# A change to a kernel

A Trainium2 kernel in raw Bass. Each change is traced through the code before it is run; then its result is given, and at the end why.

## The inputs

From the reference program:

~~~python
D_MODEL = 1024
BATCH = 1
SEQ = 512
DEPTH = 1
DEC_BATCH = 8
DEC_SEQ = 4
PAST_LEN = 4096
PAGE_SIZE = 128
RWKV_HEADS = 8
RWKV_HEAD_DIM = 64
RWKV_WIDTH = RWKV_HEADS * RWKV_HEAD_DIM
LORA_W = 64
LORA_A = 64
LORA_V = 32
LORA_G = 128
RWKV_SPLITS = (RWKV_WIDTH, 2 * RWKV_WIDTH, 3 * RWKV_WIDTH, 3 * RWKV_WIDTH + LORA_W, 3 * RWKV_WIDTH + LORA_W + LORA_A)
RWKV_COLS = 3 * RWKV_WIDTH + LORA_W + LORA_A + LORA_G
GN_EPS = RWKV_HEAD_DIM * 1e-5
CONV_WIDTH = 31
CONV_CH = 512
CONV_BUF = CONV_WIDTH - 1
N_MEM = 256
MEM_HEADS = 4
MEM_HEAD_DIM = 128
MEM_WIDTH = MEM_HEADS * MEM_HEAD_DIM
N_BRANCH = 3
OFF_GLU = RWKV_COLS
OFF_Q = OFF_GLU + 2 * CONV_CH
OFF_GATE = OFF_Q + MEM_WIDTH
IN_COLS = OFF_GATE + N_BRANCH * D_MODEL
N_EXPERTS = 128
TOP_K = 8
D_EXPERT = 256
D_SHARED = 256
ROUTED_SCALE = 2.5
MOE_BLOCK = 64
LN_EPS = 1e-5
ALPHA = (2 * DEPTH) ** 0.25
BETA = (8 * DEPTH) ** -0.25
kernel_name = 'rwkv7_conformer_memattn_moe_deepnorm_step'
~~~

The reference program's inputs, by name, type and shape:

~~~text
x_prompt: float32 [1, 512, 1024]
x_sample: float32 [8, 4, 1024]
state_wkv: float32 [1, 8, 8, 64, 64]
state_shift: float32 [1, 8, 1024]
state_conv: float32 [1, 8, 30, 512]
cache_mem_k: float32 [1, 8, 256, 4, 128]
cache_mem_v: float32 [1, 8, 256, 4, 128]
mem_prompt: float32 [1, 256, 1024]
w_in: float32 [1, 1024, 6400]
w_in_vmix: float32 [0, 1024, 32]
mu_shift: float32 [1, 1792]
mu_vmix: float32 [0, 32]
w0: float32 [1, 512]
w_up: float32 [1, 64, 512]
a0: float32 [1, 512]
a_up: float32 [1, 64, 512]
v0: float32 [0, 512]
v_up: float32 [0, 32, 512]
g_up: float32 [1, 128, 512]
k_k: float32 [1, 512]
k_a: float32 [1, 512]
r_k: float32 [1, 8, 64]
lnx_g: float32 [1, 512]
lnx_b: float32 [1, 512]
w_o_a: float32 [1, 512, 1024]
conv_w: float32 [1, 31, 512]
conv_b: float32 [1, 512]
cn_g: float32 [1, 512]
cn_b: float32 [1, 512]
w_o_b: float32 [1, 512, 1024]
w_mem_kv: float32 [1, 1024, 1024]
w_o_c: float32 [1, 512, 1024]
w_out: float32 [1, 1024, 1024]
ln1_g: float32 [1, 1024]
ln1_b: float32 [1, 1024]
ln2_g: float32 [1, 1024]
ln2_b: float32 [1, 1024]
w_router: float32 [1, 1024, 128]
b_router: float32 [1, 128]
w_e1: float32 [1, 128, 1024, 256]
w_e3: float32 [1, 128, 1024, 256]
w_e2: float32 [1, 128, 256, 1024]
w_s1: float32 [1, 1024, 256]
w_s3: float32 [1, 1024, 256]
w_s2: float32 [1, 256, 1024]
~~~

## The kernel

This version passes the check below. Parts that the changes do not touch are left out, as marked.

~~~python
from contextlib import ExitStack
import concourse.bass as bass
from concourse import mybir
F32 = mybir.dt.float32
U32 = mybir.dt.uint32
I32 = mybir.dt.int32
ALU = mybir.AluOpType
ACT = mybir.ActivationFunctionType
AX = mybir.AxisListType
ds = bass.ds
P = 128
D = 1024
KD = D // P
SEQ, BS, TS = 512, 8, 4
SB = TS + 1
NS = BS * SB
NT = SEQ + NS
HALF = NT // 2
W = 512
KW = W // P
HD = 64
CH = 64
NCH = SEQ // CH
TAPS = 31
BUF = TAPS - 1
NM = 256
MT = NM // P
MH = 4
RW = 3 * W + 64 + 64 + 128
N_RW, N_GLU, N_Q = RW // P, 2 * W // P, W // P
OFF_GLU, OFF_Q = RW, RW + 2 * W
OFF_GATE = OFF_Q + W
NE, TOPK, DE = 128, 8, 256
ALPHA = 2.0 ** 0.25
LN_EPS = 1e-5
GN_EPS = HD * 1e-5
RATE = 0.6065306597126334
ROUTED = 2.5
SLOTS = 64
FAR = 8192.0
TILES = [(i * P, P) for i in range(SEQ // P)] + [(SEQ, NS)]
NTT = len(TILES)
T_GLU, T_RW = 0, N_GLU
T_R, T_K, T_V, T_WA, T_G = T_RW, T_RW + KW, T_RW + 2 * KW, T_RW + 3 * KW, T_RW + 3 * KW + 1
T_Q = T_RW + N_RW
N_PROJ = T_Q + N_Q
PW = NT + 1
V_MU, V_W0, V_A0, V_KK, V_KA, V_RK, V_LG, V_LB, V_CB, V_CG, V_CBB = 0, 14, 18, 22, 26, 30, 34, 38, 42, 46, 50
N_VEC = 54
ARENA = 51976
WEXP = 6 * 1024
O_XT = 0
O_PROJ = O_XT + KD * NT
O_RATE = O_PROJ + N_PROJ * PW
O_AGATE = O_RATE + KW * NT
O_OUTG = O_AGATE + KW * NT
O_KKEY = O_OUTG + KW * NT
O_BKEY = O_KKEY + KW * NT
O_EXT = O_BKEY + KW * NT
O_EXS = O_EXT + KW * (SEQ + BUF)
O_CONV = O_EXS + KW * BS * (TS + BUF)
O_WBUF = O_CONV + KW * NT
O_TMP = O_WBUF + 2 * D
O_TOP = 38400
O_SPREAD = O_TOP + 2 * WEXP - P
assert O_TMP + KW + NT <= O_TOP
OUT_LOAD = 3
OUT_PROJECT = OUT_LOAD + 1 + BS + 2 * MT
OUT_WKV = OUT_PROJECT + 1
OUT_ALL = OUT_WKV + NTT
class Memory:
    def __init__(self, nc, ctx):
        self.nc, self.ctx, self.sems = nc, ctx, {}
        self.arena = self.sb("arena", [P, ARENA])
# ... lines 75 to 89 left out
        self.ps = [ctx.enter_context(nc.psum_tensor(f"bank{i}", [P, 512], F32)) for i in range(8)]
    def sb(self, name, shape, dt=F32):
        return self.ctx.enter_context(self.nc.sbuf_tensor(name, shape, dt))
    def sem(self, name):
        if name not in self.sems:
            self.sems[name] = self.nc.alloc_semaphore(name=name)
        return self.sems[name]
    def recycle(self, names):
        with self.nc.Block() as block:
            @block.gpsimd
            def _(pool):
                for name in names:
                    pool.sem_clear(self.sems[name])
        for name in names:
            self.nc.release_semaphore(self.sems.pop(name))
    def at(self, offset, *shape):
        n = 1
        for s in shape:
            n *= s
        assert offset + n <= ARENA
        v = self.arena[:, offset:offset + n]
        if len(shape) == 2:
            return v.rearrange("p (a b) -> p a b", a=shape[0])
        if len(shape) == 3:
            return v.rearrange("p (a b c) -> p a b c", a=shape[0], b=shape[1])
        if len(shape) == 4:
            return v.rearrange("p (a b c d) -> p a b c d", a=shape[0], b=shape[1], c=shape[2])
        return v
def sample_cols(ap):
    return ap.rearrange("p (b s) -> p b s", s=SB)[:, :, 1:SB]
def stage_load(nc, m, io):
# ... lines 121 to 125 left out
    exs = m.at(O_EXS, KW, BS, TS + BUF)
    ext = m.at(O_EXT, KW, SEQ + BUF)
    proj = m.at(O_PROJ, N_PROJ, PW)
    CR = BS * BUF // 2
# ... lines 130 to 144 left out
    with nc.Block() as block:
        @block.sync
        def _(sp):
            for i in range(NTT - 1):
                sp.dma_start(xtok[:, i, :], io["x_prompt"][0, i * P:(i + 1) * P, :]).then_inc(s_x[i], 16)
            sp.dma_start(xtok[0:NS:SB, NTT - 1, :], io["state_shift"][0]).then_inc(s_x[-1], 16)
            for t in range(TS):
                sp.dma_start(xtok[1 + t:NS:SB, NTT - 1, :], io["x_sample"][:, t, :]).then_inc(s_x[-1], 16)
            for u in range(2):
                sp.dma_start(m.at(O_WBUF, 2, KD, P)[:, u], io["w_in"][0].rearrange("(k p) n -> p k n", p=P)[:, :, OFF_GLU + u * P:OFF_GLU + (u + 1) * P])\
                  .then_inc(m.sem(f"w_in_loaded_{u}"), 16)
        @block.scalar
        def _(act):
            for at, name in ((V_MU, "mu_shift"), (V_W0, "w0"), (V_A0, "a0"), (V_KK, "k_k"), (V_KA, "k_a"),
                             (V_LG, "lnx_g"), (V_LB, "lnx_b"), (V_CB, "conv_b"), (V_CG, "cn_g"), (V_CBB, "cn_b")):
                v = io[name][0].rearrange("(j p) -> j p", p=P)
                act.dma_start(vrows[at:at + v.shape[0], :], v).then_inc(s_v, 16)
            act.dma_start(vrows[V_RK:V_RK + KW, :], io["r_k"][0].rearrange("(j h) n -> j (h n)", h=2)).then_inc(s_v, 16)
            act.dma_start(trows[0:TAPS * KW, :], io["conv_w"][0].rearrange("k (j p) -> (k j) p", p=P)).then_inc(s_v, 16)
            cs = io["state_conv"][0].rearrange("b i c -> (b i) c")
            for r in range(2):
                act.dma_start(crows[0:CR, r, :], cs[r * CR:(r + 1) * CR, :]).then_inc(s_cs, 16)
            act.dma_start(io["out_shift_p"][0], io["x_prompt"][:, SEQ - 1, :]).then_inc(m.sem("outputs_written"), 16)
            act.dma_start(io["out_shift_s"][0], io["x_sample"][:, TS - 1, :]).then_inc(m.sem("outputs_written"), 16)
            act.dma_start(io["out_conv_s"][0][:, 0:BUF - TS, :], io["state_conv"][0][:, TS:BUF, :])\
               .then_inc(m.sem("outputs_written"), 16)
        @block.gpsimd
        def _(pool):
# ... lines 173 to 222 left out
        def _(pe):
            pe.wait_ge(m.sem("identity_ready"), 1)
            for g, (sem, val, n, sources, _) in enumerate(groups):
                pe.wait_ge(sem, val)
                if g >= 8:
                    pe.wait_ge(s_e, g - 7)
                for k, src in enumerate(sources):
                    last = pe.transpose(m.ps[g % 8][:, k * n:(k + 1) * n] if src.shape[1] == P else None,
                                        src, m.ident[0:n, 0:n])
                last.then_inc(s_t, 1)
        @block.vector
        def _(dve):
            for g, (_, _, n, sources, out) in enumerate(groups):
                dve.wait_ge(s_t, g + 1)
                src = m.ps[g % 8][:, 0:n * len(sources)]
                if len(out.shape) == 3:
                    src = src.rearrange("p (k n) -> p k n", n=n)
                if len(out.shape) == 4:
                    src = src.rearrange("p (k b i) -> p k b i", k=KW, b=BS // 2)
                    for j in range(KW):
                        last = dve.tensor_copy(out[:, j], src[:, j])
                    last.then_inc(s_e, 1)
                    continue
                dve.tensor_copy(out, src).then_inc(s_e, 1)
            dve.wait_ge(s_e, len(groups))
            dve.memset(proj[:, :, 0:1], 0.0)
def stage_project(nc, m, io):
    xT, proj = m.at(O_XT, KD, NT), m.at(O_PROJ, N_PROJ, PW)
    ext, exs = m.at(O_EXT, KW, SEQ + BUF), m.at(O_EXS, KW, BS, TS + BUF)
    conv, wbuf, tmp = m.at(O_CONV, KW, NT), m.at(O_WBUF, 2, KD, P), m.at(O_TMP, NT)
    last_rows = m.at(O_TOP, 2, W)
    new_glu = m.at(O_TOP + 2 * W, KW, BS * TS)
    o = O_RATE
    memrow, memT = m.at(o, MT, D), m.at(o + MT * D, KD, NM)
    wkv = [m.at(o + 2 * MT * D + u * 4 * W, 4, W) for u in range(2)]
    kvrow = m.at(o + 2 * MT * D + 8 * W, MT, 2 * W)
    assert 3 * MT * D + 8 * W <= O_EXT - O_RATE
    w_in = io["w_in"][0].rearrange("(k p) n -> p k n", p=P)
    s_w = [m.sem(f"w_in_loaded_{u}") for u in range(2)]
# ... lines 262 to 264 left out
    with nc.Block() as block:
        @block.sync
        def _(sp):
            w_wa, w_g = m.at(O_LORA, W), m.at(O_LORA + W, W)
            sp.dma_start(w_wa[0:64, :], io["w_up"][0]).then_inc(m.sem("lora_weights"), 16)
            sp.dma_start(w_wa[64:128, :], io["a_up"][0]).then_inc(m.sem("lora_weights"), 16)
            sp.dma_start(w_g, io["g_up"][0]).then_inc(m.sem("lora_weights"), 16)
            for t0, tn, col in ((2, N_GLU - 2, OFF_GLU + 2 * P), (T_RW, N_RW, 0), (T_Q, N_Q, OFF_Q)):
                with sp.Fori(0, tn // 2) as i:
                    for u in range(2):
                        sp.wait_ge(s_mm, 2 * i + t0 + u - 1)
                        sp.dma_start(wbuf[:, u], w_in[:, :, ds((2 * i + u) * P + col, P)]).then_inc(s_w[u], 16)
            for t in range(MT):
                sp.dma_start(memrow[:, t, :], io["mem_prompt"][0, t * P:(t + 1) * P, :]).then_inc(m.sem("mem_loaded"), 16)
            w = io["w_mem_kv"][0].rearrange("(k p) n -> p k n", p=P)
            for n in range(4):
                if n >= 2:
                    sp.wait_ge(m.sem("mem_weights_used"), n - 1)
                sp.dma_start(wkv[n % 2], w[:, 4 * (n % 2):4 * (n % 2) + 4, (n // 2) * W:(n // 2 + 1) * W])\
                  .then_inc(m.sem(f"mem_weights_{n % 2}"), 16)
            sp.wait_ge(s_gc, 1)
            sp.dma_start(io["out_conv_p"][0, 0], last_rows[0:BUF, 0, :]).then_inc(m.sem("outputs_written"), 16)
            for b in range(BS):
                sp.dma_start(io["out_conv_s"][0, b, BUF - TS:BUF, :], last_rows[b * TS:(b + 1) * TS, 1, :])\
                  .then_inc(m.sem("outputs_written"), 16)
            sp.wait_ge(m.sem("mem_rows_copied"), 4)
            for t in range(MT):
                for x, name in enumerate(("out_mk", "out_mv")):
                    sp.dma_start(io[name][0, 0, t * P:(t + 1) * P].rearrange("m h d -> m (h d)"),
                                 kvrow[:, t, x * W:(x + 1) * W]).then_inc(m.sem("outputs_written"), 16)
            sp.wait_ge(m.sem("outputs_written"), 16 * OUT_PROJECT)
        @block.tensor
        def _(pe):
            with pe.Fori(0, N_PROJ // 2) as i:
                for u in range(2):
                    pe.wait_ge(s_w[u], 16 * i + 16)
                    pe.wait_ge(s_free, 2 * i + u + 1)
                    for k in range(KD):
                        for h in range(2):
                            mm = pe.matmul(m.ps[2 * u + h][:, 0:HALF], wbuf[:, u, k, :],
                                           xT[:, k, h * HALF:(h + 1) * HALF], start=(k == 0), stop=(k == KD - 1))
                    mm.then_inc(s_mm, 1)
            pe.wait_ge(s_glu, 1)
            for j in range(KW):
                pe.transpose(m.ps[4][0:BUF, j * P:(j + 1) * P], ext[:, j, SEQ:SEQ + BUF], m.ident[:, :])
            for j in range(KW):
                last = pe.transpose(m.ps[5][0:BS * TS, j * P:(j + 1) * P], new_glu[:, j, :], m.ident[:, :])
            last.then_inc(s_gt, 1)
            pe.wait_ge(m.sem("mem_loaded"), 32)
            pe.wait_ge(s_ev, N_PROJ)
            for g in range(4):
                for k in range(4):
                    c = 4 * (g % 2) + k
                    mm = pe.transpose(m.ps[g][:, k * P:(k + 1) * P], memrow[:, g // 2, c * P:(c + 1) * P], m.ident[:, :])
                mm.then_inc(m.sem("mem_turned"), 1)
            pe.wait_ge(m.sem("memT_ready"), 4)
            pe.wait_ge(s_gc, 1)
            for n in range(4):
                pe.wait_ge(m.sem(f"mem_weights_{n % 2}"), 16 * (n // 2 + 1))
                for t in range(MT):
                    for k in range(4):
                        mm = pe.matmul(m.ps[4 + 2 * (n // 2) + t][:, :], memT[:, 4 * (n % 2) + k, t * P:(t + 1) * P],
                                       wkv[n % 2][:, k, :], start=(n % 2 == 0 and k == 0), stop=(n % 2 == 1 and k == 3))
                mm.then_inc(m.sem("mem_weights_used"), 1)
        @block.scalar
        def _(act):
            act.sem_inc(s_free, 2)
            def copy_tiles(first, count, func):
                with act.Fori(0, count // 2) as i:
                    for u in range(2):
                        act.wait_ge(s_mm, 2 * i + first + u + 1)
                        act.activation(proj[:, ds(2 * i + first + u, 1), 1:1 + HALF], m.ps[2 * u][:, 0:HALF], func)
                        act.activation(proj[:, ds(2 * i + first + u, 1), 1 + HALF:PW], m.ps[2 * u + 1][:, 0:HALF], func)\
                           .then_inc(s_ev, 1)
                        act.wait_ge(s_ev, 2 * i + first + u + 1)
                        act.sem_inc(s_free, 1)
            copy_tiles(T_GLU, KW, ACT.Copy)
            copy_tiles(T_GLU + KW, KW, ACT.Sigmoid)
            copy_tiles(T_RW, N_RW + N_Q, ACT.Copy)
            act.wait_ge(s_gt, 1)
            act.activation(last_rows[0:BUF, 0, :], m.ps[4][0:BUF, :], ACT.Copy)
            act.activation(last_rows[0:BS * TS, 1, :], m.ps[5][0:BS * TS, :], ACT.Copy).then_inc(s_gc, 1)
            for g in range(4):
                act.wait_ge(m.sem("mem_turned"), g + 1)
                act.activation(memT[:, 4 * (g % 2):4 * (g % 2) + 4, (g // 2) * P:(g // 2 + 1) * P],
                               m.ps[g][:, :].rearrange("p (k n) -> p k n", k=4), ACT.Copy).then_inc(m.sem("memT_ready"), 1)
            for half in range(2):
                act.wait_ge(m.sem("mem_weights_used"), 2 * half + 2)
                for t in range(MT):
                    act.activation(kvrow[:, t, half * W:(half + 1) * W], m.ps[4 + 2 * half + t][:, :], ACT.Copy)\
                       .then_inc(m.sem("mem_rows_copied"), 1)
# ... lines 356 to 392 left out
O_UP = O_PROJ
O_DOWN = O_PROJ + KW * SEQ
O_BEFORE = O_EXT
SVALS = 6 * HD
O_SV = (O_PROJ + T_WA * PW, O_CONV - 2 * SVALS)
O_SVH = O_SV[0] + 2 * SVALS
O_SY = O_SV[1] - TS * HD // 2
O_SSTATE = O_WBUF + 1024
O_STMP = O_TOP + 2 * WEXP
O_MASKS = O_TOP + 3072
O_STATE = O_WBUF
O_PT = O_TOP + 5120
O_LORA = O_PT + KW * NT + KW * NS
O_PROWS = O_LORA + 2 * W + SEQ
assert O_PROWS + 6 * W <= O_SPREAD
assert O_SY >= O_EXT + KW * NT and O_SSTATE + HD * HD // 2 <= O_TOP
assert O_SVH + (TS + 1) * HD // 2 <= O_PROJ + (T_G + 1) * PW
def stage_prepare(nc, m, io):
    proj = m.at(O_PROJ, N_PROJ, PW)
# ... lines 412 to 414 left out
    up, down, before = m.at(O_UP, KW, SEQ), m.at(O_DOWN, KW, SEQ), m.at(O_BEFORE, KW, NT)
    cum, squares, factor = before, m.at(O_PT, KW, NT), m.at(O_PROWS, KW, NT)
    w_wa, w_g, restart = m.at(O_LORA, W), m.at(O_LORA + W, W), m.at(O_LORA + 2 * W, SEQ)
    one_ka, norm, decay_s = m.at(O_TMP, KW), m.at(O_TMP + KW, NT), m.at(O_PT + KW * NT, KW, NS)
    rows, spread = m.at(O_PROWS, 6, W), m.at(O_SPREAD, P)
    state, masks = m.at(O_STATE, KW, HD), m.at(O_MASKS, 5, HD)
    qri = [m.at(O_TOP + u * 768, KW, 3, HD) for u in range(2)]
    sem = m.sem
    s_lora, s_lc = sem("lora_product"), sem("lora_copied")
# ... lines 424 to 428 left out
        def _(sp):
            for q in range(6):
                sp.wait_ge(sem("sample_rows_copied"), q + 1)
                sp.dma_start(io["sample_vectors"][:, :, q, :].rearrange("h r i -> r h i"),
                             rows[0:NS, q, :].rearrange("r (h i) -> r h i", i=HD)).then_inc(sem("sample_vectors_out"), 16)
        @block.gpsimd
        def _(pool):
            pool.memset(restart, 1.0)
            pool.drain()
            pool.memset(restart[:, 0:SEQ:CH], 0.0).then_inc(sem("restart_ready"), 1)
            pool.drain()
            pool.memset(state, 0.0)
            for u in range(2):
                pool.tensor_copy(qri[u][:, :, 2, :], m.fold[:, :].rearrange("p (o c) -> p o c", o=1).to_broadcast([P, KW, HD]))
            for h in range(2):
                r = slice(h * HD, (h + 1) * HD)
                pool.drain()
                pool.tensor_copy(masks[r, 0, :], m.lower[r, r])
                pool.drain()
                pool.tensor_copy(masks[r, 1:3, :], m.upper[r, :, r])
            pool.drain()
            pool.memset(masks[:, 3:5, :], 1.0)
# ... lines 451 to 502 left out
        def _(act):
            act.activation(proj[0:64, T_WA, 1:PW], proj[0:64, T_WA, 1:PW], ACT.Tanh).then_inc(sem("rate_inputs"), 1)
            for j in range(KW):
                for x, (out, vec) in enumerate(((rate, V_W0), (agate, V_A0))):
                    g = 2 * j + x
                    act.wait_ge(s_lora, g + 1)
                    for h, (a, b) in enumerate(halves):
                        last = act.activation(out[:, j, a:b], m.ps[2 * (g % 4) + h][:, 0:HALF], ACT.Sigmoid,
                                              bias=m.vec[:, vec + j:vec + j + 1])
                    last.then_inc(s_lc, 1)
                if j == 0:
                    act.activation(proj[:, T_G, 1:PW], proj[:, T_G, 1:PW], ACT.Sigmoid).then_inc(sem("outgate_inputs"), 1)
            act.wait_ge(sem("key_sums_read"), 1)
            act.activation(norm, norm, ACT.Sqrt).then_inc(sem("key_roots"), 1)
            for j in range(KW):
                act.wait_ge(s_g, j + 1)
                for h, (a, b) in enumerate(halves):
                    last = act.activation(outg[:, j, a:b], m.ps[2 + 2 * (j % 3) + h][:, 0:HALF], ACT.Copy)
                last.then_inc(s_gc, 1)
            act.wait_ge(sem("rates_cumulated"), 4)
            act.activation(up, cum[:, :, 0:SEQ], ACT.Exp, scale=RATE)
            act.activation(down, cum[:, :, 0:SEQ], ACT.Exp, scale=-RATE)
            act.activation(decay_s, rate[:, :, SEQ:NT], ACT.Exp, scale=-RATE).then_inc(sem("sample_decay"), 1)
            act.wait_ge(sem("rates_before"), 1)
            act.drain()
            act.activation(before[:, :, 0:SEQ], squares[:, :, 0:SEQ], ACT.Exp, scale=-RATE)
            for q in range(6):
                act.wait_ge(sem("sample_rows"), q + 1)
                act.activation(rows[0:NS, q, :], m.ps[q][0:NS, :], ACT.Copy).then_inc(sem("sample_rows_copied"), 1)
        @block.vector
        def _(dve):
            for j in range(KW):
                dve.tensor_scalar(kkey[:, j, :], key[:, j, :], m.vec[:, V_KK + j:V_KK + j + 1], None, ALU.mult)
            dve.tensor_scalar(one_ka, m.vec[:, V_KA:V_KA + KW], -1.0, 1.0, ALU.mult, ALU.add)
            dve.drain()
            dve.tensor_tensor(squares, kkey, kkey, ALU.mult).then_inc(sem("key_squares"), 1)
            dve.wait_ge(sem("restart_ready"), 1)
            for j in range(KW):
                dve.wait_ge(s_lc, 2 * j + 1)
                dve.tensor_tensor_scan(cum[:, j, 0:SEQ], restart, rate[:, j, 0:SEQ], 0.0, ALU.mult, ALU.add)\
                   .then_inc(sem("rates_cumulated"), 1)
                dve.wait_ge(s_lc, 2 * j + 2)
                dve.tensor_scalar(factor[:, j, :], agate[:, j, :], m.vec[:, V_KA + j:V_KA + j + 1], one_ka[:, j:j + 1],
                                  ALU.mult, ALU.add)
                if j == 1:
                    dve.wait_ge(sem("key_sums"), 1)
                    for h, (a, b) in enumerate(halves):
                        last = dve.tensor_scalar(norm[:, a:b], m.ps[h][:, 0:HALF], 1e-24, None, ALU.max)
                    last.then_inc(sem("key_sums_read"), 1)
                dve.drain()
                dve.tensor_tensor(key[:, j, :], key[:, j, :], factor[:, j, :], ALU.mult)
            dve.wait_ge(sem("key_roots"), 1)
            dve.reciprocal(norm, norm).then_inc(sem("key_norms"), 1)
            dve.wait_ge(sem("key_sums"), 1)
            dve.tensor_tensor(squares[:, :, 0:SEQ], cum[:, :, 0:SEQ], rate[:, :, 0:SEQ], ALU.subtract)\
               .then_inc(sem("rates_before"), 1)
            for j in range(KW):
                dve.wait_ge(s_back, j + 1)
                for h, (a, b) in enumerate(halves):
                    last = dve.tensor_tensor(kkey[:, j, a:b], m.ps[(4, 6, 0, 2)[j] + h][:, 0:HALF], kkey[:, j, a:b], ALU.mult)
                last.then_inc(s_kk, 1)
            dve.drain()
            dve.tensor_tensor(factor, rec, key, ALU.mult)
            dve.drain()
            for j in range(KW):
                last = dve.tensor_scalar(factor[:, j, :], factor[:, j, :], m.vec[:, V_RK + j:V_RK + j + 1], None, ALU.mult)
            last.then_inc(sem("bonus_terms"), 1)
            dve.tensor_tensor(bkey, kkey, agate, ALU.mult).then_inc(sem("sample_keys"), 1)
            dve.drain()
            for j in range(KW):
                dve.wait_ge(s_bonus, j + 1)
                for h, (a, b) in enumerate(halves):
                    last = dve.tensor_tensor(agate[:, j, a:b], m.ps[2 * j + h][:, 0:HALF], val[:, j, a:b], ALU.mult)
                last.then_inc(s_bc, 1)
def wkv_programs(m, io):
    proj = m.at(O_PROJ, N_PROJ, PW)
    rec, key, val = (proj[:, t:t + KW, 1:PW] for t in (T_R, T_K, T_V))
    yout = rec
    kkey, bkey = m.at(O_KKEY, KW, NT), m.at(O_BKEY, KW, NT)
    up, down, before = m.at(O_UP, KW, SEQ), m.at(O_DOWN, KW, SEQ), m.at(O_BEFORE, KW, NT)
    o = O_TOP
    qri, o = [m.at(o + u * 768, KW, 3, HD) for u in range(2)], o + 1536
    bvec, o = [m.at(o + u * 256, KW, HD) for u in range(2)], o + 512
    kvec, o = [m.at(o + u * 256, KW, HD) for u in range(2)], o + 512
    vvec, o = [m.at(o + u * 256, KW, HD) for u in range(2)], o + 512
    assert o == O_MASKS
    masks, o = m.at(o, 5, HD), o + 5 * HD
    xs, o = m.at(o, KW, 4, HD), o + 1024
    ys, o = m.at(o, KW, 4, HD), o + 1024
    grown, o = [m.at(o + u * 768, KW, 3, HD) for u in range(2)], o + 1536
    rhs, o = m.at(o, KW, HD), o + 256
    sa, o = m.at(o, KW, HD), o + 256
    assert o <= O_PROWS
    state, sdec = m.at(O_STATE, KW, HD), m.at(O_WBUF + 256, KW, HD)
    sout, o = m.at(o, KW, P), o + KW * P
    assert o <= O_TOP + 8192
    LEVELS = 6
    heads = [slice(h * HD, (h + 1) * HD) for h in range(2)]
    sem = m.sem
    s_bd, s_v = sem("chunk_vectors"), sem("chunk_values")
    s_gram, s_ma, s_mb = sem("gram"), sem("gram_masked"), sem("key_gram_masked")
    s_sq, s_na, s_r = sem("squared"), sem("squared_copied"), sem("inverse_grown")
    s_u, s_un, s_sa, s_sac = sem("rhs_done"), sem("rhs_copied"), sem("sa_done"), sem("sa_copied")
    s_y, s_yc, s_st, s_sd = sem("y_done"), sem("y_copied"), sem("state_product"), sem("state_done")
    def a(p):
        return m.ps[p]
    def b(p):
        return m.ps[KW + p]
    def level_bank(p, lv):
        return (a, b)[lv % 2](p)
    def chunks(eng, body):
        with eng.Fori(0, NCH // 2 - 1) as i:
            for u in range(2):
                body(2 * i + u, u, True)
        body(NCH - 2, 0, True)
        body(NCH - 1, 1, False)
    R32 = HD // 2
    sv2 = [m.at(x, 2, 6, HD) for x in O_SV]
    vh, ssa = m.at(O_SVH, TS, R32), m.at(O_SVH + TS * R32, R32)
    sy, st, stmp = m.at(O_SY, TS, R32), m.at(O_SSTATE, R32, HD), m.at(O_STMP, 8, HD)
    def sync(sp):
        sp.wait_ge(sem("sample_vectors_out"), 96)
        vectors = io["sample_vectors"].rearrange("h (b s) q i -> (h b) (s q i)", s=SB)
        for v in range(2):
            for x in range(2):
                sp.dma_start(sv2[x][64 * v:64 * v + 64].rearrange("p t q i -> p (t q i)"),
                             vectors[:, (1 + 2 * x) * SVALS:(3 + 2 * x) * SVALS]).then_inc(sem("sample_in"), 16)
            for h in range(8):
                sp.dma_start(st[64 * v + 8 * h:64 * v + 8 * h + 8].rearrange("p a b -> p (a b)"),
                             io["state_wkv"][0, :, h, v * R32:(v + 1) * R32, :].rearrange("b v k -> b (v k)"))\
                  .then_inc(sem("sample_in"), 16)
    def gpsimd(pool):
        pool.memset(yout[:, :, SEQ:NT], 0.0)
        def row_sums(out):
            n = HD // 2
            while n > 1:
                pool.tensor_tensor(stmp[:, :, 0:n], stmp[:, :, 0:n], stmp[:, :, n:2 * n], ALU.add)
                pool.drain()
                n //= 2
            pool.tensor_tensor(out, stmp[:, :, 0], stmp[:, :, 1], ALU.add)
        def sample_step(t):
            sv = sv2[t // 2]
            def bk(q_):
                return sv[:, t % 2, q_:q_ + 1, :].to_broadcast([P, 8, HD])
            for g in range(4):
                rows = slice(8 * g, 8 * g + 8)
                s = st[:, rows, :]
                def bv(x):
                    return x.rearrange("p (v o) -> p v o", o=1).to_broadcast([P, 8, HD])
                pool.tensor_tensor(stmp[:], s, bk(4), ALU.mult)
                pool.drain()
                pool.tensor_tensor(s, s, bk(1), ALU.mult)
                row_sums(ssa[:, rows])
                pool.drain()
                pool.tensor_tensor(stmp[:], bk(5), bv(ssa[:, rows]), ALU.mult)
                pool.drain()
                pool.tensor_tensor(s, s, stmp[:], ALU.subtract)
                pool.drain()
                pool.tensor_tensor(stmp[:], bk(2), bv(vh[:, t, rows]), ALU.mult)
                pool.drain()
                pool.tensor_tensor(s, s, stmp[:], ALU.add)
                pool.drain()
                pool.tensor_tensor(stmp[:], s, bk(0), ALU.mult)
                pool.drain()
                row_sums(sy[:, t, rows])
                pool.drain()
        pool.wait_ge(sem("sample_in"), 16 * 20)
        for v in range(2):
            pool.drain()
            for t in range(TS):
                pool.tensor_copy(vh[64 * v:64 * v + 64, t], sv2[t // 2][64 * v:64 * v + 64, t % 2, 3, v * R32:(v + 1) * R32])
        pool.drain()
        for t in range(TS):
            sample_step(t)
        pool.drain()
        pool.sem_inc(sem("sample_steps_done"), 1)
    def tensor(pe):
        def product(out, w, x, **flags):
            for r in heads:
                mm = pe.matmul(out[r], w[r], x[r], **flags)
            return mm
        def chunk(n, u):
            pe.wait_ge(s_bd, n + 1)
            pe.wait_ge(s_v, n + 1)
            for p in range(KW):
                moving = qri[u][:, p].rearrange("p q t -> p (q t)")
                pe.wait_ge(s_sd, 4 * n + p + 1)
                product(a(p)[:, 0:64], qri[u][:, p, 0, :], bvec[u][:, p, :], start=True, stop=True)
                product(a(p)[:, 64:256], bvec[u][:, p, :], moving, start=True, stop=True)
                pe.wait_ge(s_yc, 4 * n + p + 1)
                product(b(p)[:, 0:192], kvec[u][:, p, :], moving, start=True, stop=True)
                product(b(p)[:, 192:256], vvec[u][:, p, :], m.fold[:, :], start=True, stop=True).then_inc(s_gram, 1)
            for lv in range(LEVELS):
                for p in range(KW):
                    out, g = level_bank(p, lv), grown[lv % 2][:, p]
                    if lv == 0:
                        pe.wait_ge(s_ma, 4 * n + p + 1)
                        product(out[:, 64:128], xs[:, p, 0, :], xs[:, p, 1, :], start=True, stop=True)
                        product(out[:, 128:192], xs[:, p, 1, :], xs[:, p, 0, :], start=True, stop=True).then_inc(s_sq, 1)
                        continue
                    if lv == 1:
                        pe.wait_ge(s_mb, 4 * n + p + 1)
                        pe.wait_ge(s_na, 20 * n + p + 1)
                    else:
                        pe.wait_ge(s_r, 20 * n + KW * (lv - 2) + p + 1)
                    cols = 128 if lv < LEVELS - 2 else 64
                    last = product(out[:, 0:cols], g[:, 2, :], g[:, 0:2].rearrange("p q t -> p (q t)")[:, 0:cols],
                                   start=True, stop=True)
                    if lv < LEVELS - 1:
                        last = product(out[:, 128:192], g[:, 1, :], g[:, 2, :], start=True, stop=True)
                    last.then_inc(s_sq, 1)
            for p in range(KW):
                product(a(p)[:, 0:64], qri[u][:, p, 0, :], state[:, p, :], start=True, stop=False)
                product(a(p)[:, 0:64], ys[:, p, 0, :], ys[:, p, 3, :], start=False, stop=True).then_inc(s_u, 1)
            for p in range(KW):
                pe.wait_ge(s_r, 20 * n + KW * (LEVELS - 2) + p + 1)
                pe.wait_ge(s_un, 4 * n + p + 1)
                product(a(p)[:, 64:128], grown[LEVELS % 2][:, p, 0, :], rhs[:, p, :], start=True, stop=True).then_inc(s_sa, 1)
                product(b(p)[:, 0:64], state[:, p, :], qri[u][:, p, 1, :], start=True, stop=False)
                product(b(p)[:, 0:64], ys[:, p, 3, :], ys[:, p, 1, :], start=False, stop=False)
            for p in range(KW):
                pe.wait_ge(s_sac, 4 * n + p + 1)
                product(a(p)[:, 128:192], xs[:, p, 3, :], sa[:, p, :], start=True, stop=False)
                product(a(p)[:, 128:192], ys[:, p, 2, :], ys[:, p, 3, :], start=False, stop=True).then_inc(s_st, 1)
                product(b(p)[:, 0:64], sa[:, p, :], xs[:, p, 2, :], start=False, stop=True).then_inc(s_y, 1)
        for n in range(NCH):
            chunk(n, n % 2)
        pe.wait_ge(s_sd, 4 * NCH + 4)
        pe.wait_ge(s_yc, 4 * NCH + 1)
        for p in range(KW):
            last = pe.transpose(m.ps[KW][0:HD, p * P:(p + 1) * P], state[:, p, :], m.ident[:, :])
        last.then_inc(sem("state_turned"), 1)
    def scalar(act):
        def values(n, u):
            act.activation(vvec[u], val[:, :, ds(n * CH, CH)], ACT.Copy).then_inc(s_v, 1)
        def chunk(n, u, more):
            if more:
                values(n + 1, 1 - u)
            for lv in range(LEVELS - 1):
                for p in range(KW):
                    act.wait_ge(s_sq, 24 * n + KW * lv + p + 1)
                    first = 1 if lv < LEVELS - 2 else 2
                    act.activation(grown[(lv + 1) % 2][:, p, first:3].rearrange("p q t -> p (q t)"),
                                   level_bank(p, lv)[:, first * HD:3 * HD], ACT.Copy).then_inc(s_na, 1)
            for p in range(KW):
                act.wait_ge(s_u, 4 * n + p + 1)
                act.activation(rhs[:, p, :], a(p)[:, 0:64], ACT.Copy, scale=-1.0).then_inc(s_un, 1)
            for p in range(KW):
                act.wait_ge(s_sa, 4 * n + p + 1)
                act.activation(sa[:, p, :], a(p)[:, 64:128], ACT.Copy).then_inc(s_sac, 1)
            for p in range(KW):
                act.wait_ge(s_y, 4 * n + p + 1)
                act.activation(yout[:, p, ds(n * CH, CH)], b(p)[:, 0:64], ACT.Copy).then_inc(s_yc, 1)
        act.sem_inc(s_yc, 4)
        values(0, 0)
        chunks(act, chunk)
        act.wait_ge(sem("state_turned"), 1)
        act.activation(sout[0:HD].rearrange("p a b -> p (a b)"), m.ps[KW][0:HD, :], ACT.Copy).then_inc(sem("state_rows"), 1)
        act.wait_ge(sem("state_rows"), 1)
        act.dma_start(io["out_wkv_p"][0, 0].rearrange("h v k -> v h k"),
                      sout[0:HD].rearrange("p a (b k) -> p (a b) k", k=HD)).then_inc(sem("outputs_written"), 16)
        act.wait_ge(sem("outputs_written"), 16 * OUT_WKV)
    def vector(dve):
        def vectors(n, u):
            cols = ds(n * CH, CH)
            dve.tensor_tensor(qri[u][:, :, 0, :], kkey[:, :, cols], before[:, :, cols], ALU.mult)
            dve.tensor_tensor(bvec[u], bkey[:, :, cols], up[:, :, cols], ALU.mult)
            dve.tensor_tensor(qri[u][:, :, 1, :], rec[:, :, cols], down[:, :, cols], ALU.mult)
            dve.tensor_tensor(kvec[u], key[:, :, cols], up[:, :, cols], ALU.mult).then_inc(s_bd, 1)
        def chunk(n, u, more):
            for p in range(KW):
                dve.wait_ge(s_gram, 4 * n + p + 1)
                dve.tensor_tensor(xs[:, p], a(p)[:, 0:256].rearrange("p (q t) -> p q t", q=4), masks[:, 0:4], ALU.mult)\
                   .then_inc(s_ma, 1)
                dve.drain()
                dve.tensor_tensor(grown[1][:, p, 0, :], m.fold[:, :], xs[:, p, 1, :], ALU.subtract)
                dve.tensor_tensor(ys[:, p], b(p)[:, 0:256].rearrange("p (q t) -> p q t", q=4), masks[:, 1:5], ALU.mult)\
                   .then_inc(s_mb, 1)
            if more:
                vectors(n + 1, 1 - u)
            for lv in range(1, LEVELS):
                for p in range(KW):
                    if lv < LEVELS - 1:
                        dve.wait_ge(s_na, 20 * n + KW * lv + p + 1)
                    else:
                        dve.wait_ge(s_sq, 24 * n + KW * lv + p + 1)
                    dve.tensor_tensor(grown[(lv + 1) % 2][:, p, 0, :], level_bank(p, lv)[:, 0:64],
                                      grown[lv % 2][:, p, 0, :], ALU.add).then_inc(s_r, 1)
            for p in range(KW):
                dve.tensor_scalar(sdec[:, p, :], state[:, p, :], down[:, p, ds(n * CH + CH - 1, 1)], None, ALU.mult)
            dve.drain()
            for p in range(KW):
                dve.wait_ge(s_st, 4 * n + p + 1)
                dve.wait_ge(s_sa, 4 * n + p + 1)
                dve.scalar_tensor_tensor(out=state[:, p, :], in0=a(p)[:, 128:192],
                                         scalar=down[:, p, ds(n * CH + CH - 1, 1)],
                                         in1=sdec[:, p, :], op0=ALU.mult, op1=ALU.add).then_inc(s_sd, 1)
        dve.sem_inc(s_sd, 4)
        vectors(0, 0)
        chunks(dve, chunk)
    return sync, gpsimd, tensor, scalar, vector
WKV_ONLY = ("chunk_vectors", "chunk_values", "gram", "gram_masked", "key_gram_masked", "sample_steps_done", "squared", "squared_copied",
            "inverse_grown", "rhs_done", "rhs_copied", "sa_done", "sa_copied", "y_done", "y_copied", "state_product", "state_done", "state_turned", "state_rows", "lora_product", "lora_copied", "outgate_product", "outgate_copied", "norms_spread", "keys_normed", "bonus_sums",
            "bonus_done", "rate_inputs", "outgate_inputs", "key_sums_read", "key_roots", "restart_ready", "sample_keys",
            "key_squares", "key_sums", "key_norms", "rates_before", "rates_cumulated", "sample_decay", "sample_rows",
            "sample_rows_copied", "bonus_terms")
O_ATT = O_RATE
def attend_programs(m, io):
    proj = m.at(O_PROJ, N_PROJ, PW)
    q = proj[:, T_Q:T_Q + MH, 1:PW]
    yv = proj[:, T_R:T_R + KW, 1:PW]
    att = m.at(O_ATT, MH, NT)
    vcache = m.at(O_TOP, BS, MT, W)
    kcache = [m.at(O_TOP + 8192 + u * 1024, MT, W) for u in range(2)]
    kcT = [m.at(O_TOP + 10240 + u * 1024, MH, NM) for u in range(2)]
    kvrow = m.at(O_PROJ + T_K * PW, MT, 2 * W)
    assert T_K * PW + MT * D <= T_Q * PW
    o = O_KKEY
    kT, o = m.at(o, MH, NM), o + 1024
    probs, o = m.at(o, 4, NM), o + 1024
    probsT, o = m.at(o, MT, SEQ), o + 1024
    srows, o = m.at(o, BS, P), o + 1024
    assert o <= O_BKEY + KW * NT
    sy, st = m.at(O_SY, TS, HD // 2), m.at(O_SSTATE, HD // 2, HD)
    syrow = m.at(O_EXT, W)
    stats = m.at(O_EXT + KW * NT, 24)
    smax, sneg, ssum, sinv = (m.at(O_EXT + W + x * BS, BS) for x in range(4))
    sprob = m.at(O_PROJ, BS, NM)
    sprobT = m.at(O_PROJ + BS * NM, BS, MT, P)
    assert 2 * BS * NM <= 2 * KW * PW
    WIN = 32
    assert O_EXT + KW * NT + 24 <= O_SY
    SCALE = float(P) ** -0.5
    sem = m.sem
    R32 = HD // 2
    def sync(sp):
        kc = io["cache_mem_k"][0].rearrange("b (t p) h d -> b p t (h d)", p=P)
        vc = io["cache_mem_v"][0].rearrange("b (t p) h d -> b p t (h d)", p=P)
        for b in range(2):
            sp.dma_start(kcache[b], kc[b]).then_inc(sem(f"key_cache_{b}"), 16)
        sp.wait_ge(sem("chunk_vectors"), NCH)
        for t in range(MT):
            for x, name in enumerate(("out_mk", "out_mv")):
                sp.dma_start(kvrow[:, t, x * W:(x + 1) * W],
                             io[name][0, 0, t * P:(t + 1) * P].rearrange("m h d -> m (h d)")).then_inc(sem("mem_rows_loaded"), 16)
        sp.wait_ge(sem("state_done"), 4 * NCH + 4)
        sp.wait_ge(sem("y_copied"), 4 * NCH + 4)
        for b in range(BS):
            sp.dma_start(vcache[:, b], vc[b]).then_inc(sem("value_cache"), 16)
            if b + 2 < BS:
                sp.wait_ge(sem("key_cache_turned"), b + 1)
                sp.dma_start(kcache[b % 2], kc[b + 2]).then_inc(sem(f"key_cache_{b % 2}"), 16)
# ... lines 855 to 875 left out
        pe.wait_ge(sem("state_rows"), 1)
# ... lines 877 to 974 left out
            last.then_inc(sem("scores_read"), 1)
            sample_exp(2 * h)
            key_cacheT(2 * h + 1)
            act.wait_ge(sem("probs_turned"), h + 1)
            for t in range(MT):
                act.activation(probsT[:, t, :], m.ps[4 + t][:, :], ACT.Copy).then_inc(sem("probsT_ready"), 1)
            act.wait_ge(sem("att_done"), h + 1)
            act.activation(att[:, h, 0:SEQ], m.ps[6][:, :], ACT.Copy).then_inc(sem("att_copied"), 1)
            sample_exp(2 * h + 1)
        for g in range(2):
            act.wait_ge(sem("sprob_turned"), g + 1)
            act.activation(sprobT[:, 2 * g:2 * g + 2].rearrange("p b t n -> p (b t n)"), m.ps[2 + g][:, :], ACT.Copy)\
               .then_inc(sem("sprobT_ready"), 1)
        for g in range(2):
            act.wait_ge(sem("sample_att"), g + 1)
            act.activation(srows[:, 4 * g:4 * g + 4, :].rearrange("p b d -> p (b d)"), m.ps[g][:, :], ACT.Copy)\
               .then_inc(sem("sample_att_copied"), 1)
        act.wait_ge(sem("att_zeroed"), 1)
        for g in range(2):
            act.wait_ge(sem("sample_att_turned"), g + 1)
            at = SEQ + 4 * SB * g
            for h in range(MH):
                act.activation(sample_cols(att[:, h, at:at + 4 * SB]),
                               m.ps[6 + g][:, :].rearrange("p (b c) -> p b c", b=4)[:, :, (h + 1) * WIN - TS:(h + 1) * WIN],
                               ACT.Copy)
    def vector(dve):
        def softmax_head(h):
            dve.wait_ge(sem("scores_done"), h + 1)
            for g in range(2):
                dve.tensor_reduce(stats[:, 4 + 2 * g:6 + 2 * g], m.ps[2 + g][:, :].rearrange("p (k n) -> p k n", k=2),
                                  AX.X, ALU.max)
            dve.drain()
            if h >= 1:
                dve.wait_ge(sem("probs_turned"), h)
            dve.tensor_scalar(stats[:, 0:4], stats[:, 4:8], -SCALE, None, ALU.mult).then_inc(sem("maxima"), 1)
        def normalise_head(h):
            dve.wait_ge(sem("scores_read"), h + 1)
            dve.reciprocal(stats[:, 12:16], stats[:, 8:12])
            dve.drain()
            for i in range(4):
                last = dve.tensor_scalar(probs[:, i, :], probs[:, i, :], stats[:, 12 + i:13 + i], None, ALU.mult)
            last.then_inc(sem("probs_ready"), 1)
        def sample_max(b):
            dve.wait_ge(sem("sample_scores"), b + 1)
            dve.tensor_reduce(smax[:, b:b + 1], m.ps[7][:, (b % 2) * NM:(b % 2 + 1) * NM], AX.X, ALU.max)
            dve.drain()
            dve.tensor_scalar(sneg[:, b:b + 1], smax[:, b:b + 1], -SCALE, None, ALU.mult).then_inc(sem("sample_maxima"), 1)
        def sample_normalise(b):
            dve.wait_ge(sem("sprob_raw"), b + 1)
            dve.reciprocal(sinv[:, b:b + 1], ssum[:, b:b + 1])
            dve.drain()
            dve.tensor_scalar(sprob[:, b, :], sprob[:, b, :], sinv[:, b:b + 1], None, ALU.mult).then_inc(sem("sprob_ready"), 1)
        dve.memset(att[:, :, SEQ:NT], 0.0).then_inc(sem("att_zeroed"), 1)
        for h in range(MH):
            softmax_head(h)
            if h >= 1:
                sample_normalise(2 * h - 1)
            sample_max(2 * h)
            normalise_head(h)
            sample_normalise(2 * h)
            sample_max(2 * h + 1)
        sample_normalise(BS - 1)
        for g in range(2, 4):
            dve.wait_ge(sem("sprob_turned"), g + 1)
            dve.tensor_copy(sprobT[:, 2 * g:2 * g + 2].rearrange("p b t n -> p (b t n)"), m.ps[2 + g][:, :])\
               .then_inc(sem("sprobT_ready"), 1)
        dve.wait_ge(sem("sample_y_turned"), 1)
        for j in range(KW):
            dve.tensor_copy(sample_cols(yv[:, j, SEQ:NT]),
                                   m.ps[0][:, j * 32:(j + 1) * 32].rearrange("p (b t) -> p b t", b=BS))
    return sync, tensor, scalar, vector
def stage_wkv_attend(nc, m, io):
    wkv_sync, wkv_gpsimd, wkv_tensor, wkv_scalar, wkv_vector = wkv_programs(m, io)
    att_sync, att_tensor, att_scalar, att_vector = attend_programs(m, io)
    with nc.Block() as block:
        @block.sync
        def _(sp):
            wkv_sync(sp)
            att_sync(sp)
        @block.gpsimd
        def _(pool):
            wkv_gpsimd(pool)
        @block.tensor
        def _(pe):
            wkv_tensor(pe)
            att_tensor(pe)
        @block.scalar
        def _(act):
            wkv_scalar(act)
            att_scalar(act)
        @block.vector
        def _(dve):
            wkv_vector(dve)
            att_vector(dve)
O_GW = O_PROJ + T_K * PW
O_OW = O_GW + 2 * D
O_GATE = O_OW + 2 * W
O_GTMP = O_GATE + 2 * NT
assert O_GTMP + NT <= O_PROJ + (T_Q + N_Q) * PW
O_MERGED = O_KKEY
assert O_MERGED + KD * NT <= O_EXT
def load_w13(sp, m, io, e, buf, sem):
    w = m.at(O_WEXP[buf], 3, 2 * D)
    for x, name in enumerate(("w_e1", "w_e3")):
        src = io[name][0][ds(e, 1)].rearrange("e (p c) n -> p (e c n)", c=KD)
        sp.dma_start(w[:, x, :], src).then_inc(sem, 16)
def load_w2(sp, m, io, e, buf, sem):
    w = m.at(O_WEXP[buf], 3, 2 * D)
    src = io["w_e2"][0][ds(e, 1)].rearrange("e (p c) n -> p (e c n)", c=2)
    sp.dma_start(w[:, 2, :], src).then_inc(sem, 16)
def prefetch_expert(sp, m, io, e):
    load_w13(sp, m, io, e, e, m.sem(f"expert_w13_{e // 2}"))
    load_w2(sp, m, io, e, e, m.sem(f"expert_w2_{e // 2}"))
def stage_merge(nc, m, io):
    xT, proj = m.at(O_XT, KD, NT), m.at(O_PROJ, N_PROJ, PW)
    yv, conv = proj[:, T_R:T_R + KW, 1:PW], m.at(O_CONV, KW, NT)
    bonus, outg = m.at(O_AGATE, KW, NT), m.at(O_OUTG, KW, NT)
    order = ((2, "w_o_c", m.at(O_ATT, KW, NT)), (1, "w_o_b", conv), (0, "w_o_a", yv))
    gw = [m.at(O_GW + u * D, KD, P) for u in range(2)]
    ow = [m.at(O_OW + u * W, KW, P) for u in range(2)]
    gate, gtmp = m.at(O_GATE, 2, NT), m.at(O_GTMP, NT)
    merged = m.at(O_MERGED, KD, NT)
    ysq = m.at(O_EXT, KW, NT)
    csq, means = m.at(O_PROJ, KW, NT), m.at(O_PROJ + KW * NT, KW, NT)
    cdev = means[:, 0, :]
    wout, ws = m.at(O_WOUT, KD, D), [m.at(o, KD, DE) for o in O_WS]
    w_in = io["w_in"][0].rearrange("(k p) n -> p k n", p=P)
    sem = m.sem
    s_g, s_o = sem("gate_product"), sem("branch_product")
    s_sig, s_free, s_m = sem("gates_ready"), sem("merge_banks_free"), sem("branch_merged")
    s_ns, s_nr = sem("norm_sums"), sem("norm_sums_read")
    I = KD // 2
    with nc.Block() as block:
        @block.sync
        def _(sp):
            def load(x, u, tile):
                b, name, _ = order[x]
                w_o = io[name][0].rearrange("(k p) n -> p k n", p=P)
                sp.dma_start(gw[u], w_in[:, :, ds(tile * P + OFF_GATE + b * D, P)]).then_inc(sem(f"branch_weights_{u}"), 16)
                sp.dma_start(ow[u], w_o[:, :, ds(tile * P, P)]).then_inc(sem(f"branch_weights_{u}"), 16)
            for x in range(3):
                if x == 0:
                    load(0, 0, 0)
                    load(0, 1, 1)
                if x == 1:
                    w = io["w_out"][0].rearrange("(k p) n -> p k n", p=P)
                    for k in range(0, KD, 4):
                        sp.dma_start(wout[:, k:k + 4, :], w[:, k:k + 4, :]).then_inc(sem("w_out_loaded"), 16)
                if x == 2:
                    for y, name in enumerate(("w_s1", "w_s3")):
                        sp.dma_start(ws[y], io[name][0].rearrange("(k p) n -> p k n", p=P)).then_inc(sem("shared_loaded"), 16)
                with sp.Fori(1 if x == 0 else 0, I) as i:
                    for u in range(2):
                        sp.wait_ge(s_o, 8 * x + 2 * i + u - 1)
                        load(x, u, 2 * i + u)
        @block.tensor
        def _(pe):
            def step(x, i, u):
                pe.wait_ge(sem(f"branch_weights_{u}"), 32 * I * x + 32 * i + 32)
                pe.wait_ge(s_free, 8 * x + 2 * i + u + 1)
                for k in range(KD):
                    for h in range(2):
                        mm = pe.matmul(m.ps[4 * u + h][:, 0:HALF], gw[u][:, k, :], xT[:, k, h * HALF:(h + 1) * HALF],
                                       start=(k == 0), stop=(k == KD - 1))
                mm.then_inc(s_g, 1)
                for k in range(KW):
                    for h in range(2):
                        mm = pe.matmul(m.ps[4 * u + 2 + h][:, 0:HALF], ow[u][:, k, :],
                                       order[x][2][:, k, h * HALF:(h + 1) * HALF], start=(k == 0), stop=(k == KW - 1))
                mm.then_inc(s_o, 1)
            def head_sums(src):
                for j in range(KW):
                    for h in range(2):
                        mm = pe.matmul(m.ps[2 * j + h][:, 0:HALF], m.heads[:, :], src[:, j, h * HALF:(h + 1) * HALF],
                                       start=True, stop=True)
                mm.then_inc(s_ns, 1)
            def channel_sums(src):
                for h in range(2):
                    for j in range(KW):
                        mm = pe.matmul(m.ps[h][:, 0:HALF], m.ones[:, :], src[:, j, h * HALF:(h + 1) * HALF],
                                       start=(j == 0), stop=(j == KW - 1))
                mm.then_inc(s_ns, 1)
# ... lines 1157 to 1275 left out
O_WOUT = O_TOP
O_XROWS = O_PROJ + 8 * D
O_LNZ = O_XROWS + 2 * D
O_WS = (O_LNZ + 2 * D, O_RATE)
assert O_GTMP + NT <= O_WS[0] and O_WS[0] + KD * DE <= O_RATE
O_JUNK = O_RATE + KD * DE
O_WR = O_JUNK + D
O_BR = O_WR + D
O_MSTAT = O_BR + NE
O_SCORE = O_MSTAT + 64
O_WEXP = (O_TOP, O_TOP + WEXP, 0, WEXP)
AHEAD = 2
NEP = NE + 2 * AHEAD
O_PLACE = O_SCORE + NTT * NE
O_HT = O_MERGED + KD * NT
O_INFO = O_HT + KD * NT
O_LN = O_INFO + NTT * NEP * 3
assert O_PLACE + NTT * NEP <= O_MERGED and O_LN + 2 * D <= O_TOP
O_SACT = O_MERGED
O_SSAM = O_SACT + 2 * NT
O_ROUTE = O_SACT + 4 * NT
assert O_ROUTE + 3 * NTT * NE + 8 * NTT + 32 <= O_HT
O_OH = O_TOP + 2 * WEXP
O_GATES = O_OH + 2 * NTT * P
assert O_GATES + 4 <= ARENA
O_XG = 2 * WEXP
O_XTE = O_XG + 2 * D
assert O_XTE + 2 * KD * P <= O_WS[0]
O_YG = O_HT
O_HE = O_YG + 2 * D
O_SE = O_HE + DE
O_HTE = O_SE + DE
assert O_HTE + DE <= O_INFO
O_RES = O_XTE + 2 * KD * P
O_W2S = O_RES + NTT * D
assert O_W2S + 2 * D <= O_PLACE
ABSENT = 4096.0
MAX_ROUNDS = (BS * TS + SEQ + SLOTS - 1) // SLOTS
NP = NE // 2
SHARED_BANKS = ((7, 3), (1, 2), (7, 3), (1, 2))
SHARED_GROUPS = ((0, 0), (1, 0), (0, 1), (1, 1))
def stage_mix_experts(nc, m, io):
# ... lines 1318 to 1334 left out
    sem = m.sem
# ... lines 1336 to 1350 left out
    S = SLOTS
# ... lines 1352 to 1717 left out
O_PART = (0, TOPK * D, O_TOP, O_SSAM + 2 * BS * TS, 0)
O_CSTAT = O_PLACE
assert 2 * TOPK * D <= O_RES and O_PART[3] + TOPK * D <= O_LN and O_CSTAT + 8 * NTT <= O_SACT and O_TOP + TOPK * D + D <= ARENA
RES_ROWS = [P] * (NTT - 1) + [BS * TS]
def stage_combine(nc, m, io):
    part, z = [m.at(o, TOPK, D) for o in O_PART], m.at(O_RES, NTT, D)
    lnp, stats = m.at(O_LN, 2, D), m.at(O_CSTAT, NTT, 8)
    ssam = m.at(O_SSAM, 2, BS * TS)
    sact, w2s, junk = m.at(O_SACT, 2, NT), m.at(O_W2S, 2, D), m.at(O_TOP + TOPK * D, D)
    sem = m.sem
    s_low, s_high, s_sum, s_sq, s_var, s_dev, s_y = (
        sem(f"final_{x}") for x in ("low_ranks", "high_ranks", "sum", "squares", "variance", "deviation", "rows"))
    def bank(i, h):
        return m.ps[2 * (i % 4) + h]
    with nc.Block() as block:
        @block.sync
        def _(sp):
            routed = io["routed_rows"].rearrange("(t k) d -> t k d", k=TOPK)
            for i, (c0, n) in enumerate(TILES[:-1]):
                for x in range(2):
                    sp.dma_start(part[i][:, 4 * x:4 * x + 4, :], routed[c0:c0 + n, 4 * x:4 * x + 4, :])\
                      .then_inc(sem(f"parts_{x}_loaded_{i}"), 16)
            sp.wait_ge(s_low, 1)
            sp.wait_ge(s_high, 1)
            for x in range(2):
                for t in range(TS):
                    sp.dma_start(part[-1][t:BS * TS:TS, 4 * x:4 * x + 4, :], routed[SEQ + 1 + t:NT:SB, 4 * x:4 * x + 4, :])\
                      .then_inc(sem(f"parts_{x}_loaded_{NTT - 1}"), 16)
            for i, (c0, n) in enumerate(TILES):
                sp.wait_ge(s_y, i + 1)
                if i < NTT - 1:
                    sp.dma_start(io["out_y_p"][0, c0:c0 + n, :], z[:, i, :]).then_inc(sem("outputs_written"), 16)
                else:
                    sp.dma_start(io["out_y_s"].rearrange("b t d -> (b t) d"), z[0:BS * TS, i, :]).then_inc(sem("outputs_written"), 16)
            sp.wait_ge(sem("outputs_written"), 16 * OUT_ALL)
        @block.tensor
        def _(pe):
            pe.wait_ge(sem("shared_down_loaded"), 16)
            for i, n in enumerate(RES_ROWS):
                if i >= 4:
                    pe.wait_ge(s_sum, i - 3)
                for h in range(2):
                    cols = slice(h * 512, (h + 1) * 512)
                    for j in range(2):
                        rows = sact[:, j, i * P:(i + 1) * P] if i < NTT - 1 else ssam[:, j, :]
                        pe.matmul(bank(i, h)[0:n, :], rows, w2s[:, j, cols], start=(j == 0), stop=False)
                pe.wait_ge(sem(f"parts_0_loaded_{i}"), 16 if i < NTT - 1 else 16 * TS)
                for k in range(4):
                    for h in range(2):
                        cols = slice(h * 512, (h + 1) * 512)
                        mm = pe.matmul(bank(i, h)[0:n, :], m.ident[0:n, 0:n], part[i][0:n, k, cols], start=False, stop=(k == 3))
                mm.then_inc(s_low, 1)
        @block.scalar
        def _(act):
            for i, n in enumerate(RES_ROWS):
                zi, st = z[0:n, i, :], stats[0:n, i, :]
                act.wait_ge(s_sum, i + 1)
                act.activation(junk[0:n, :], zi, ACT.Square, bias=st[:, 1:2], accum_out=st[:, 2:3]).then_inc(s_sq, 1)
                act.wait_ge(s_sq, i + 1)
                act.activation(st[:, 4:5], st[:, 2:3], ACT.Sqrt, scale=1.0 / D, bias=m.eps[0:n, 1:2]).then_inc(s_dev, 1)
                act.wait_ge(s_var, i + 1)
                act.activation(zi, zi, ACT.Identity, scale=st[:, 5:6], bias=st[:, 6:7]).then_inc(sem("final_normed"), 1)
# ... lines 1780 to 1822 left out
STAGES = (stage_load, stage_project, stage_prepare, stage_wkv_attend, stage_merge, stage_mix_experts,
          stage_combine)
SHAPES = {
# ... lines 1826 to 1835 left out
OUTPUTS = [
# ... lines 1837 to 1840 left out
def build(nc):
    io = {n: nc.dram_tensor(f"in_{n}", s, F32, kind="ExternalInput").ap() for n, s in SHAPES.items()}
    io |= {n: nc.dram_tensor(n, s, F32, kind="ExternalOutput").ap() for n, s in OUTPUTS}
    io["sample_vectors"] = nc.dram_tensor("sample_vectors", (8, NS, 6, HD), F32, kind="Internal").ap()
    io["sample_y"] = nc.dram_tensor("sample_y", (2, 8, BS, TS, HD // 2), F32, kind="Internal").ap()
    io["h_rows"] = nc.dram_tensor("h_rows", (NT, D), F32, kind="Internal").ap()
    io["routed_rows"] = nc.dram_tensor("routed_rows", (NT * TOPK, D), F32, kind="Internal").ap()
# ... lines 1848 to 1863 left out
~~~

## The check

Each version is built for the chip and then run in the instruction-level simulator with its race detector on. The run must end, and the outputs must be finite and agree with the reference within bounds. A version can fail by a data race, a semaphore race, a deadlock, NaN or inf, wrong values, a read of memory that it has not written, or a refusal by the build. The simulator fills memory that was never written with NaN and refuses most reads of bytes that still belong to an earlier tile.

## Change 1, to the kernel above

~~~diff
--- before.py
+++ after.py
@@ -594,8 +594,7 @@
     sa, o = m.at(o, KW, HD), o + 256
     assert o <= O_PROWS
     state, sdec = m.at(O_STATE, KW, HD), m.at(O_WBUF + 256, KW, HD)
-    sout, o = m.at(o, KW, P), o + KW * P
-    assert o <= O_TOP + 8192
+    sout = m.at(O_EXT + 1024, KW, P)
     LEVELS = 6
     heads = [slice(h * HD, (h + 1) * HD) for h in range(2)]
     sem = m.sem
@@ -761,7 +760,6 @@
         act.wait_ge(sem("state_rows"), 1)
         act.dma_start(io["out_wkv_p"][0, 0].rearrange("h v k -> v h k"),
                       sout[0:HD].rearrange("p a (b k) -> p (a b) k", k=HD)).then_inc(sem("outputs_written"), 16)
-        act.wait_ge(sem("outputs_written"), 16 * OUT_WKV)
     def vector(dve):
         def vectors(n, u):
             cols = ds(n * CH, CH)
@@ -1062,6 +1060,7 @@
         def _(act):
             wkv_scalar(act)
             att_scalar(act)
+            act.wait_ge(m.sem("outputs_written"), 16 * OUT_WKV)
         @block.vector
         def _(dve):
             wkv_vector(dve)
~~~

### Trace

1. The diff, hunk by hunk.
 - Hunk 1: `sout` becomes `m.at(O_EXT + 1024, KW, P)`. It no longer advances `o`, and the `O_TOP + 8192` assert goes.
 - Hunk 2: `act.wait_ge(sem("outputs_written"), 16 * OUT_WKV)` leaves the end of `wkv_scalar`.
 - Hunk 3: the same wait, same value, goes after `att_scalar(act)`.

2. Sizes. SB = 5, NS = 40 and NT = 552, so KW*NT = 2208. The new `sout` is 4*128 = 512 floats, occupying O_EXT+1024 to O_EXT+1536. Shape and dtype are unchanged. No later printed line of `wkv_programs` reads `o`. The old place was O_TOP+7488 to O_TOP+8000: 3072+320+2048+1536+512 = 7488.

3. Who else owns the new bytes? `before` spans O_EXT to O_EXT+2208, so it covers them entirely; the floats fall in its rows j = 1 and j = 2. Its reader in this stage is `kkey[:, :, cols], before[:, :, cols]` in `vectors`. The last call is `vectors(7, 1)`, made from chunk 6.

4. Can `sout` be written while DVE still reads `before`? The write waits `state_turned` 1. PE raises that after `pe.wait_ge(s_sd, 4 * NCH + 4)`, which is 36: 4 seeded plus 4 for each of 8 chunks. The last four increments come in chunk 7. They follow `vectors(7, 1)`, chunk 7's wait on gram products, and a `dve.drain()`. PE also needed `s_bd` 8, signalled by the last instruction of `vectors(7, 1)`, to make those products. The reads are therefore finished. The ACT write of `before` belongs to stage_prepare, an earlier stage.

5. The attend buffers near O_EXT. `syrow` is +0 to +512. `smax, sneg, ssum, sinv` take +512 to +544. `stats` is +2208 to +2232. O_CONV = O_EXT + 4*542 + 4*8*34 = O_EXT+3256, so `O_SV[1]` is +2488 and `O_SY` is +2360. `kT`, `probs`, `probsT` and `srows` lie in O_KKEY to O_KKEY+4096, below O_BKEY+2208 = O_KKEY+4416, which does not pass O_EXT. `att` starts at O_RATE and has KW*NT floats. `sprob` and `sprobT` end at O_PROJ+4096. The range +1024 to +1536 meets none of these. Parts of the sync, tensor and scalar programs are left out; the arena buffers defined at the head of `attend_programs` are all printed.

6. What did the removed wait protect? The `sout` DMA read. At the old place, `vcache` (O_TOP to O_TOP+8192, 1024 per b) would overwrite it at b = 7. That load comes after `sp.wait_ge(sem("key_cache_turned"), b + 1)`, whose increment is in unseen lines. With `sout` moved, `vcache[:, 7]` and `sout` are disjoint, so early release of ACT exposes nothing there.

7. Does ACT starting attend work earlier expose anything else? ACT is still held at `state_turned` and `state_rows`. DVE's reads of `down` (O_PROJ), which `sprob` overlays, precede the `s_sd` value 36 that PE awaited. Bank 4 holds the transposed state; the ACT copy reads it, and `pe.wait_ge(sem("state_rows"), 1)` orders PE's later use. `pe.wait_ge(s_yc, 4 * NCH + 1)` guards that bank's earlier read too. A DMA completion orders none of these.

8. The output DMA itself. `act.wait_ge(sem("state_rows"), 1)` remains before it, so the copy has landed. It reads `sout[0:HD]`, all 512 columns, exactly what the copy writes. No NaN-filled partition is touched.

9. Semaphore counts. OUT_PROJECT = 3+1+8+4 = 16, OUT_WKV = 17. Stage_project's sync waits for 256; the `sout` DMA brings 272. Could `out_wkv_s`, presumably stored in unseen lines, raise `outputs_written` and meet the later wait instead? OUT_ALL = 17+5 = 22, and stage_combine's five row stores account for the five. One more increment would leave the final wait of 352 short of the true total and ambiguous in the passing version. The counting therefore leaves room for only the `sout` DMA here, and the moved wait has a single source.

10. Deadlock? The DMA is issued before any attend work on the ACT queue and depends on nothing later. The moved wait is ACT's last instruction in the block, so it blocks no other engine inside it.

11. Reuse afterwards. stage_merge places `ysq` at O_EXT, over `sout`, and `merged` at O_KKEY. ACT finishes the block only after 272, so the DMA read is complete before the next Block. The Trainium skill's DMA page treats the full completion count as proof that the data has landed, and this wait asks for the full 16.

12. Weighing. No fault stands. The riskiest new access is the ACT write to O_EXT+1024 over `before`, closed by `pe.wait_ge(s_sd, 4 * NCH + 4)` ahead of `state_turned`. The DMA read held open through attention is closed by disjoint ranges and the moved wait. The remaining doubt is an unseen access, so the forecast is a pass.

Verdict before the run: it passes the check (chance of passing: 91 in 100).

### Result

The version passed the check. It also gave the right result on a Trainium2 chip.

## Why change 1 passed

A near version failed with a data race:

~~~text
RaceCondition: Single-core race (core 0)
WRITE(arena) without proper synchronization with prior op READ(arena) which is Pool instruction #191, but this WRITE is only synchronized with Pool instructions through #55.
Prior Instruction I-1488 :  PL TensorTensor out=[dt.float32@arena_set+50688:[[51976, 128], [1, 512]]] in=[dt.float32@arena_set+37346:[[51976, 128], [1, 512]], dt.float32@arena_set+15860:[[51976, 128], [0, 8], [1, 64]]] op=AluOpType.mult 
Current Instruction I-4479 : ACT Activation wait:S[state_turned]>=1 out=[dt.float32@arena_set+37346:[[51976, 64], [1, 512]]] in=[dt.float32@bank4_set:[[512, 64], [1, 512]], 0, 1, 0] func=ActivationFunctionType.Copy  update:S[state_rows]++1
~~~

From that version to this one:

~~~diff
--- before.py
+++ after.py
@@ -595,6 +595,5 @@
     assert o <= O_PROWS
     state, sdec = m.at(O_STATE, KW, HD), m.at(O_WBUF + 256, KW, HD)
-    sout = m.at(O_TMP, KW, P)
-    assert O_TMP + KW * P <= O_TOP
+    sout = m.at(O_EXT + 1024, KW, P)
     LEVELS = 6
     heads = [slice(h * HD, (h + 1) * HD) for h in range(2)]
~~~

The weakest point is Pool. While ACT copies the state into `sout`, the sample steps may still run: ACT waits only `state_turned`, which PE raises after waits on DVE and ACT counts. Pool's `sem_inc(sem("sample_steps_done"), 1)` comes after all steps and is no part of that chain.

The near version placed `sout` at `O_TMP`, 37346 to 37858. Pool's `st` begins at `O_SSTATE` = 36322 and holds 2048 floats, to 38370. Offset 37346 is `st` row 16. The message names the pair: Pool's `pool.tensor_tensor(stmp[:], s, bk(0), ALU.mult)` (recounted from 15860: t = 1, g = 2), against the ACT write. ACT was ordered with Pool only through #55; the read is #191.

Here `sout = m.at(O_EXT + 1024, KW, P)` is 30858 to 31370. `sy` starts at 32194, `sv2[1]` at 32322, `st` at 36322, `stmp` at 50688; `sv2[0]`, `vh` and `ssa` lie in `proj`. Pool touches none of it. The range's former owner, `before`, is last read in `vectors(7, 1)`, ordered by `pe.wait_ge(s_sd, 4 * NCH + 4)`. `sout` no longer meets `vcache`, and the moved wait still precedes the block's end. The rule, that such an overlap needs proper synchronization, comes from the message; the addresses come from the code.

The trace in hindsight. The forecast was right. Steps 3 to 5 decided it: the former owner's reads are ordered, and `sy` and `O_SV[1]` lie clear. No step asks whether Pool is still running or places `st`, the buffer that the near version hit; step 12's "riskiest new access" is `before` alone.

Step 7 is false: "`down` (O_PROJ), which `sprob` overlays". `down` is at `O_DOWN` = O_PROJ + 2048, overlaid by `sprobT`; `sprob` overlays `up`. The ordering it cites still holds for `down`.

Step 9 infers from the total of 352 that no unseen line raises `outputs_written`; step 6 leaves `key_cache_turned` to left-out lines. The simulator pass and the chip's right result fit both, in the runs made; neither line is printed.

To carry over. When a scratch buffer is moved onto reused arena bytes, compare its range with every buffer of each engine that the writer has not waited for, here among others Pool's `st`, `sy` and `sv2`, as well as with the range's former owner.
